# A change to a kernel

A Trainium2 kernel in Tile. Each change is traced through the code before it is run; then its result is given, and at the end why.

## The inputs

From the reference program:

~~~python
D_MODEL = 1024
BATCH = 1
SEQ = 256
DEPTH = 2
GRID_W = 64
CTX_LEN = 256
HEAD_DIM = 64
ROPE_BASE = 10000.0
RMS_EPS = 1e-6
QBLOCK = 128
NEG_INF = -1e30
N_MOD = 6
NA_HEADS = 8
NA_KR = 8
NA_KC = 16
SWA_HEADS = 8
SWA_KV_HEADS = 2
SWA_GROUP = SWA_HEADS // SWA_KV_HEADS
SWA_WINDOW = 128
MLA_HEADS = 8
MLA_Q_RANK = 256
MLA_KV_RANK = 128
MLA_NOPE = 64
MLA_ROPE = 32
MLA_V = 64
DIFF_HEADS = 4
DIFF_QK = 64
DIFF_V = 2 * DIFF_QK
PEER_HEADS = 8
PEER_NKEYS = 128
PEER_EXPERTS = PEER_NKEYS * PEER_NKEYS
PEER_DQ = 256
PEER_TOPK = 16
PEER_TBLOCK = 128
AB_SPLITS = (NA_HEADS * HEAD_DIM,) * 3 + (SWA_HEADS * HEAD_DIM, SWA_KV_HEADS * HEAD_DIM, SWA_KV_HEADS * HEAD_DIM)
AB_IN = sum(AB_SPLITS)
CD_SPLITS = (MLA_Q_RANK, MLA_KV_RANK, MLA_ROPE, DIFF_HEADS * 2 * DIFF_QK, DIFF_HEADS * 2 * DIFF_QK, DIFF_HEADS * DIFF_V)
CD_IN = sum(CD_SPLITS)
MIX_WIDTH = NA_HEADS * HEAD_DIM + SWA_HEADS * HEAD_DIM
kernel_name = 'hybrid_prefix_na_swa_mla_diff_peer'
def setup_inputs(seed: int = 0) -> dict:
    key = jax.random.key(seed)
    ks = iter(jax.random.split(key, 32))
    n_even = (DEPTH + 1) // 2
    n_odd = DEPTH // 2
    def normal(shape, scale):
        return jax.random.normal(next(ks), shape, jnp.float32) * scale
    def gain(shape):
        return 1.0 + 0.02 * jax.random.normal(next(ks), shape, jnp.float32)
    D = D_MODEL
    return {
        'x': normal((BATCH, SEQ, D), 1.0),
        'c': normal((BATCH, D), 1.0),
        'ctx': normal((BATCH, CTX_LEN, D), 1.0),
        'c_ctx': normal((D,), 1.0),
        'ada_w': normal((DEPTH, D, N_MOD * D), 0.5 * D ** -0.5),
        'ada_b': normal((DEPTH, N_MOD * D), 0.02),
        'norm1_g': gain((DEPTH, D)),
        'norm2_g': gain((DEPTH, D)),
        'w_out': normal((DEPTH, MIX_WIDTH, D), MIX_WIDTH ** -0.5),
        'peer_wq': normal((DEPTH, D, PEER_HEADS * PEER_DQ), D ** -0.5),
        'peer_keys': normal((DEPTH, 2, PEER_NKEYS, PEER_DQ // 2), (PEER_DQ // 2) ** -0.5),
        'peer_u': normal((DEPTH, PEER_EXPERTS, D), D ** -0.5),
        'peer_v': normal((DEPTH, PEER_EXPERTS, D), PEER_HEADS ** -0.5),
        'ab_w_in': normal((n_even, D, AB_IN), D ** -0.5),
        'na_rpb': normal((n_even, NA_HEADS, 2 * NA_KR - 1, 2 * NA_KC - 1), 0.2),
        'swa_sink': normal((n_even, SWA_HEADS), 0.5),
        'cd_w_in': normal((n_odd, D, CD_IN), D ** -0.5),
        'mla_q_norm_g': gain((n_odd, MLA_Q_RANK)),
        'mla_w_uq': normal((n_odd, MLA_Q_RANK, MLA_HEADS * (MLA_NOPE + MLA_ROPE)), MLA_Q_RANK ** -0.5),
        'mla_kv_norm_g': gain((n_odd, MLA_KV_RANK)),
        'mla_w_ukv': normal((n_odd, MLA_KV_RANK, MLA_HEADS * (MLA_NOPE + MLA_V)), MLA_KV_RANK ** -0.5),
        'diff_lambda': normal((n_odd, 4, DIFF_QK), 0.1),
        'diff_subln_g': gain((n_odd, DIFF_V)),
        'final_norm_g': gain((D,)),
    }
def setup_inputs(seed=0):
    import zlib
    import numpy as np
    out = dict(_drawn_inputs(seed))
    spreads = {}
    factors = {'norm1_g': 8.0,
     'norm2_g': 4.332,
     'na_rpb': 8.0,
     'swa_sink': 8.0,
     'mla_q_norm_g': 8.0,
     'mla_kv_norm_g': 8.0,
     'diff_subln_g': 8.0,
     'final_norm_g': 2.903}
    for name, (base, spread) in spreads.items():
        noise = np.random.default_rng([zlib.crc32(name.encode()), seed]).standard_normal(out[name].shape)
        drawn = base * np.exp(spread * noise) if base else spread * noise
        out[name] = jnp.asarray(drawn.astype(out[name].dtype))
    for name, factor in factors.items():
        out[name] = (out[name] * factor).astype(out[name].dtype)
    return out
~~~

## The kernel

This version passes the check below. Parts that the changes do not touch are left out, as marked.

~~~python
import math
from contextlib import ExitStack
import numpy as np
import concourse.bass as bass
import concourse.tile as tile
from concourse import mybir
from concourse._compat import with_exitstack
F = mybir.dt.float32
R = mybir.dt.float32r
H = mybir.dt.float16
I32 = mybir.dt.int32
U32 = mybir.dt.uint32
AF = mybir.ActivationFunctionType
OP = mybir.AluOpType
AX = mybir.AxisListType
PSUM = bass.MemoryType.PSUM
DRAM = bass.MemoryType.DRAM
D = 1024
NCH = 128
EPS = 1e-6
NEG = -1e30
FMIN = -3e38
LAM_INIT = 0.8 - 0.6 * math.exp(-0.3)
MLA_SCALE = 96 ** -0.5
LAG = (25, 40)
LATE = 12
RW = 3
ADA_LOAD = 4
EARLY = (1, 1)
AGRP = (2,)
YLAG = (3, 3)
ADA_WAIT = 2
GPIPE = 2
FSTEP = 2
GSCALE = 16384.0
TAIL = (4, 5)
RSTEP = 4
U_AHEAD = (1, 2)
CAND = ((0, 1, 16, 0), (1, 3, 8, 16), (4, 4, 4, 40), (8, 8, 1, 56))
CAND_LO = (0, 16, 24, 32, 40, 44, 48, 52, 56, 57, 58, 59, 60, 61, 62, 63)
PK = {}
# ... lines 42 to 46 left out
PK_W = _o
CK = {}
# ... lines 49 to 52 left out
CK_W = _o
M_BUFS = {
# ... lines 55 to 57 left out
W_BUFS = {"rt": 8, "ijgt": 1, "gl": 1, "stage": 2, "a2": 2}
MAIN = {"v": 3, "vs": 4, "g": 2, "w2": 3}
GAT = {"gr": 6, "hn": 1, "ga": 1, "idx": 1, "ix": 3}
WB = (5, 6)
M_PS = {"s2": 2, "b": 4}
P_PS = {"b": 8}
class Phase:
    def __init__(self, tc, name, bufs, space=None):
        self.stack, self.bufs = ExitStack(), bufs
        kw = {} if space is None else {"space": space}
        self.pool = self.stack.enter_context(tc.tile_pool(name=name, bufs=1, reuse_waits="tile", **kw))
    def t(self, tag, shape, dtype=F, name=None):
        return self.pool.tile(list(shape), dtype, name=name or tag, tag=tag, bufs=self.bufs[tag])
    def close(self):
        self.stack.close()
class Kernel:
    def __init__(self, ctx, tc, A, out, dbg=None):
        self.tc, self.nc, self.A, self.out, self.dbg = tc, tc.nc, A, out, dbg or {}
        self.cp = ctx.enter_context(tc.tile_pool(name="consts", bufs=1))
        self.hp = ctx.enter_context(tc.tile_pool(name="hpool", bufs=2))
        self.wp = ctx.enter_context(tc.tile_pool(name="wpool", bufs=1))
        self.dp = ctx.enter_context(tc.tile_pool(name="dram", bufs=1, space=DRAM))
    def const(self, shape, dtype=F, name="c"):
        return self.cp.tile(shape, dtype, name=name, tag=name, bufs=1)
    def small(self, shape, name):
        return self.cp.tile(shape, F, name=name, tag="small", bufs=32)
    def wraw_t(self):
        return self.wp.tile([128, 1024], F, name="w", tag="w", bufs=WB[0])
    def wsp_t(self):
        return self.wp.tile([128, 1024], R, name="ws", tag="ws", bufs=WB[1])
    def hpair(self):
        return (self.hp.tile([128, 8, 512], R, name="hh", tag="H"), self.hp.tile([128, 8, 512], R, name="hl", tag="H"))
    def ps(self, shape=(128, 512)):
        return self.pq.t("b", shape, name="p")
    def show(self, name, ap, dst=None):
        if name in self.dbg:
            d = self.dbg[name]
            self.nc.sync.dma_start(dst(d) if dst else d, ap)
    def pk(self, n):
        o, w = PK[n]
        return self.pkt[:, o:o + w]
    def ck(self, n):
        o, w = CK[n]
        return self.ckt[:, o:o + w]
    def start_weights(self):
        A = self.A
        q = []
        for v in (0, 1):
            q += self.ada_specs(0, v)
        q += [(("win", b), A["ab_in"][b], 1024, True) for b in range(14)]
        q += [(("av", b), A["ab_v"][b], 1024, True) for b in range(4)]
        for v in (2, 3, 4):
            q += self.ada_specs(0, v)
        q += [(("wout0", b), A["w_out"][0, b], 1024, True) for b in range(8)]
        q += self.ada_specs(0, 5)
        q += [(("wq0", b), A["wq"][0, b], 1024, True) for b in range(16)]
        for v in (0, 1):
            q += self.ada_specs(1, v)
        self.w1_at = len(q)
        q += self.ada_specs(1, 2)
        q += [(("ckv", b), A["cd_ckv"][b], 768, True) for b in range(4)]
        q += [(("cdin", b), A["cd_in"][b], 1024, True) for b in range(9)]
        q += [(("dv", b), A["cd_v"][b], 1024, True) for b in range(4)]
        q += [(("uq", 0), A["uq_n"], 1024, True), (("uq", 1), A["uq_r"], 512, True), (("ukv", 0), A["ukv"], 1024, True)]
        for v in (3, 4):
            q += self.ada_specs(1, v)
        q += [(("wout1", b), A["w_out"][1, b], 1024, True) for b in range(8)]
        q += self.ada_specs(1, 5)
        q += [(("wq1", b), A["wq"][1, b], 1024, True) for b in range(16)]
        self.wq_, self.wl, self.wsp, self.wt = q, 0, 0, 0
        self.wraw, self.whi = {}, {}
        self.w_end = self.w1_at
    def ada_specs(self, l, v):
        return [(("ada", l, b), self.A["ada_w"][l, b], 1024, False) for b in range(8 * v, 8 * v + 8)]
    def w_load(self, upto):
        while self.wl < min(upto, self.w_end):
            key, ap, w, split = self.wq_[self.wl]
            t = self.wraw_t()
            self.nc.sync.dma_start(t[:, :w], ap)
            self.wraw[self.wl] = t
            self.wl += 1
    def split(self, raw, hi, lo):
        self.nc.scalar.copy(hi, raw)
        self.nc.vector.tensor_tensor(lo, raw, hi.bitcast(F), op=OP.subtract)
    def w_split(self, upto):
        while self.wsp < min(upto, self.w_end):
            key, ap, w, split = self.wq_[self.wsp]
            if split:
                t = self.wraw.pop(self.wsp)
                h, o = self.wsp_t(), self.wsp_t()
                self.split(t[:, :w], h[:, :w], o[:, :w])
                self.whi[self.wsp] = (h, o)
            self.wsp += 1
    def take(self, key, load=4, split=1):
        i = self.wt
        assert self.wq_[i][0] == key, (self.wq_[i][0], key)
        self.w_load(i + 1 + load)
        self.w_split(i + 1 + split)
        self.wt += 1
        return self.whi.pop(i) if i in self.whi else self.wraw.pop(i)
    def mm3(self, out, lh, ll, rh, rl, start, stop):
        m = self.nc.tensor.matmul
        m(out, lh, rh, start=start, stop=False)
        m(out, lh, rl, start=False, stop=False)
        m(out, ll, rh, start=False, stop=stop)
    def proj_t(self, key, hh, hl, c=512, **kw):
        wh, wl = self.take(key, **kw)
        p = self.ps()
        for k in range(8):
            b = slice(k * 128, (k + 1) * 128)
            self.mm3(p[:, :c], wh[:, b], wl[:, b], hh[:, k, :c], hl[:, k, :c], k == 0, k == 7)
        return p
    def proj_n(self, name, hh, hl, width, nt=4):
        ps = [self.ps() for _ in range(nt)]
        for b in range(4):
            wh, wl = self.take((name, b))
            for q in range(2):
                c = slice(q * width, (q + 1) * width)
                for t in range(nt):
                    tt = slice(t * 128, (t + 1) * 128)
                    self.mm3(ps[t][:, :width], hh[:, 2 * b + q, tt], hl[:, 2 * b + q, tt],
                             wh[:, c], wl[:, c], b == 0 and q == 0, b == 3 and q == 1)
        return ps
    def transpose(self, out, x):
        self.nc.tensor.transpose(out, x, self.ck("ident"))
    def ada(self, l, v, pool):
        nc = self.nc
        gate = v in (2, 5)
        if not gate:
            o = self.mod[l, v] = self.const([128, 8, 2], name=f"mod{l}{v}")
        for half in range(2):
            n = 2 * v + half
            cols = slice(n * 512, n * 512 + 512)
            bt = pool.t("a2", [128, 512], name="bt")
            nc.gpsimd.memset(bt, 0.0)
            nc.sync.dma_start(bt[0:2, :], self.A["ada_b"][l, cols].partition_broadcast(2))
            rt = pool.t("a2", [128, 512], name="ar")
            p = self.ps()
            for b in range(4):
                w = self.take(("ada", l, 4 * n + b), load=ADA_LOAD)
                for q in range(2):
                    for j in range(4):
                        k = 2 * j + q
                        nc.tensor.matmul(p[32 * j:32 * j + 32, b * 128:(b + 1) * 128], self.cs[:, k, :],
                                         w[:, k * 128:(k + 1) * 128], start=(q == 0), stop=(q == 1),
                                         tile_position=(0, 32 * j))
                if b % 2:
                    yield
            nc.vector.tensor_tensor(rt, p, bt, op=OP.add)
            for _ in range(ADA_WAIT):
                yield
            if gate:
                for s in range(2 if l == 0 else 1):
                    g = pool.t("a2", [128, 512], name="gbo")
                    p = self.ps()
                    nc.tensor.matmul(p, self.ck("selb")[:, s * 128:(s + 1) * 128], rt, start=True, stop=True)
                    nc.scalar.copy(g, p)
                    nc.sync.dma_start(self.gb[l, v // 3, s][:, half * 512:half * 512 + 512], g)
                    yield
                continue
            p = self.ps([128, 8])
            for k in range(4):
                nc.tensor.matmul(p[:, 2 * k:2 * k + 2], rt[:, k * 128:(k + 1) * 128], self.ck("sel"),
                                 start=True, stop=True)
            oh = o[:, half * 4:half * 4 + 4, :]
            ph = p.rearrange("p (k s) -> p k s", s=2)
            if v in (0, 3):
                nc.vector.tensor_copy(oh, ph)
            else:
                g = self.pk("n%d_%d" % (1 if v == 1 else 2, l))[:, half * 4:half * 4 + 4]
                nc.vector.scalar_tensor_tensor(oh, ph, 1.0, g[:, :, None].to_broadcast([128, 4, 2]), op0=OP.add,
                                               op1=OP.mult)
            yield
    def rstd(self, ss, n, width):
        nc = self.nc
        m = self.small([128, n], "rsm")
        nc.vector.tensor_scalar(m, ss, 1.0 / width, EPS, op0=OP.mult, op1=OP.add)
        o = self.small([128, n], "rso")
        nc.gpsimd.tensor_tensor(o, m, self.mhalf[:, :n], op=OP.pow)
        return o
    def norm_mod(self, xs, l, vsh, vsc, filler=()):
        nc = self.nc
        T = len(xs)
        xn = []
        for t, x in enumerate(xs):
            ss = self.small([128, 1], "ss")
            n = self.m.t("q4", [128, 1024], name="xn")
            nc.scalar.activation(n, x, AF.Square, accum_out=ss)
            rs = self.rstd(ss, 1, D)
            nc.vector.tensor_scalar(n, x, rs, None, op0=OP.mult)
            xn.append(n)
        for _ in filler:
            pass
        hh, hl = self.hpair()
        sh, sc = self.mod[l, vsh], self.mod[l, vsc]
        for k in range(8):
            p = self.ps()
            for t in range(T):
                self.transpose(p[:, t * 128:(t + 1) * 128], xn[t][:, k * 128:(k + 1) * 128])
            fu = self.m.t("h2", [128, 512], name="fu")
            for s in range(T // 2):
                c = slice(s * 256, s * 256 + 256)
                nc.scalar.activation(hh[:, k, c], p[:, c], AF.Identity, bias=sh[:, k, s:s + 1],
                                     scale=sc[:, k, s:s + 1])
                nc.vector.tensor_scalar(fu[:, c], p[:, c], sc[:, k, s:s + 1], sh[:, k, s:s + 1],
                                        op0=OP.mult, op1=OP.add)
            c = slice(0, T * 128)
            nc.vector.tensor_tensor(hl[:, k, c], fu[:, c], hh[:, k, c].bitcast(F), op=OP.subtract)
        return hh, hl
    def rope(self, x, p, perm, cos, sin, n):
        self.nc.scalar.copy(x[:, :n], p[:, :n])
        self.rope_end()
        self.roping = (x, perm, cos, sin)
    def rope_end(self):
        nc = self.nc
        if self.roping is None:
            return
        x, perm, cos, sin = self.roping
        self.roping = None
        p2 = self.ps([128, 256])
        nc.tensor.matmul(p2, perm, x[:, :256], start=True, stop=True)
        t = self.m.t("h2", [128, 256], name="rt")
        nc.vector.tensor_tensor(t, p2, sin, op=OP.mult)
        nc.vector.tensor_tensor(x[:, :256], x[:, :256], cos, op=OP.mult)
        nc.vector.tensor_tensor(x[:, :256], x[:, :256], t, op=OP.add)
    def out_proj(self, l, yh, yl, src, T):
        nc = self.nc
        gs, xs = [], []
        for t in range(T):
            x = self.m.t("q4", [128, 1024], name="x")
            nc.sync.dma_start(x, src[t])
            xs.append(x)
        for s in range(T // 2):
            g = self.m.t("g4", [128, 1024], name="gb")
            nc.sync.dma_start(g, self.gb[l, 0, s])
            gs.append(g)
        for half in range(2):
            c = slice(half * 512, half * 512 + 512)
            ps = [self.ps() for _ in range(T)]
            for b in range(4):
                wh, wl = self.take(("wout%d" % l, half * 4 + b))
                for q in range(2):
                    wc = slice(q * 512, q * 512 + 512)
                    for t in range(T):
                        tt = slice(t * 128, (t + 1) * 128)
                        self.mm3(ps[t], yh[:, 2 * b + q, tt], yl[:, 2 * b + q, tt], wh[:, wc],
                                 wl[:, wc], b == 0 and q == 0, b == 3 and q == 1)
            for t in range(T):
                tmp = self.m.t("h2", [128, 512], name="yt")
                nc.vector.tensor_tensor(tmp, ps[t], gs[t // 2][:, c], op=OP.mult)
                nc.vector.tensor_tensor(xs[t][:, c], xs[t][:, c], tmp, op=OP.add)
        return xs
    def probs1(self, P, S, scale, sink=None, bias=None):
        nc = self.nc
        mx = self.small([128, 2], "mx")
        if bias is not None:
            for s in range(2):
                nc.vector.tensor_tensor_reduce(P[:, s], S[:, s], bias[s], 1.0, FMIN, OP.add, OP.max, mx[:, s:s + 1])
            src = P
        else:
            nc.vector.tensor_reduce(mx, S, axis=AX.X, op=OP.max)
            src = S
        nm = self.small([128, 2], "nm")
        nc.vector.tensor_scalar(nm, mx, -scale, None, op0=OP.mult)
        if sink is not None:
            nc.vector.tensor_tensor(nm, nm, sink, op=OP.min)
        sm = self.small([128, 4], "sm")
        for s in range(2):
            nc.scalar.activation(P[:, s], src[:, s], AF.Exp, bias=nm[:, s:s + 1], scale=scale,
                                 accum_out=sm[:, s:s + 1])
        if sink is not None:
            d = self.small([128, 2], "dsk")
            nc.vector.tensor_tensor(d, nm, sink, op=OP.subtract)
            nc.scalar.activation(sm[:, 2:4], d, AF.Exp)
        return sm
    def probs2(self, sm, sink):
        nc = self.nc
        if sink is not None:
            nc.vector.tensor_tensor(sm[:, 0:2], sm[:, 0:2], sm[:, 2:4], op=OP.add)
        rc = self.small([128, 2], "rc")
        nc.vector.reciprocal(rc, sm[:, 0:2])
        return rc
    def flip(self, x, nk, eng):
        p = self.ps([128, nk, 128])
        for k in range(nk):
            self.transpose(p[:, k, :], x[:, k * 128:(k + 1) * 128])
        t = self.m.t("PT", [128, nk, 128])
        if eng:
            self.nc.vector.tensor_copy(t, p)
        else:
            self.nc.scalar.copy(t, p)
        return t
    def mixer0(self, xs):
        nc = self.nc
        A = self.A
        hh, hl = self.norm_mod(xs, 0, 0, 1)
        self.show("h0", hh.bitcast(F))
        rp = self.m.t("rp", [128, 4, 256])
        nc.sync.dma_start(rp, A["rope"])
        mask = self.m.t("mask", [128, 2, 512])
        nc.sync.dma_start(mask, A["swamask"])
        qk = []
        for b in range(13):
            if b % 2 == 0:
                pair = self.m.t("q4", [128, 2, 512], name="qk")
            p = self.proj_t(("win", b), hh, hl)
            x = pair[:, b % 2, :]
            if b >= 8:
                self.rope(x, p, self.ck("r64"), rp[:, 0, :], rp[:, 1, :], 512)
            else:
                nc.scalar.copy(x, p)
            qk.append(x)
        p = self.proj_t(("win", 13), hh, hl)
        bvt = self.m.t("h2", [128, 512], name="bvt")
        nc.scalar.copy(bvt, p)
# ... lines 373 to 382 left out
        def fill():
            for v in (2, 3, 4):
                yield from self.ada(0, v, self.m)
        filler = fill()
        def unit_s(kind, c, qs, ctx):
            qT = qk[c] if kind == "a" else qk[8 + c]
            kT = qk[4 + c] if kind == "a" else qk[12]
            k0 = 256 if ctx else 0
            S = self.pq.t("s2", [128, 2, 512])
            for s in range(2):
                nc.tensor.matmul(S[:, s, k0:512], qT[64 * s:64 * s + 64, qs * 128:qs * 128 + 128],
                                 kT[64 * s:64 * s + 64, k0:512], start=True, stop=True, tile_position=(64 * s, 0))
            return S[:, :, k0:512]
        def unit_p(kind, c, qs, ctx, S):
            P = self.m.t("P", [128, 2, 512])[:, :, :256 if ctx else 512]
# ... lines 398 to 408 left out
        def unit_n(kind, c, qs, ctx, P, sm, sink):
            rc = self.probs2(sm, sink)
            for s in range(2):
                nc.vector.tensor_scalar(P[:, s], P[:, s], rc[:, s:s + 1], None, op0=OP.mult)
            return P
        def unit_y(kind, c, qs, ctx, P):
            nk = 2 if ctx else 4
            y = self.ps([128, 128])
            PT = [self.flip(P[:, s], nk, s) for s in range(2)]
# ... lines 418 to 430 left out
        S, P, N = {}, {}, {}
        for i in range(n + YLAG[0]):
            if i < n:
                S[i] = unit_s(*units[i])
            next(filler, None)
            if 0 <= i - 1 < n:
                P[i - 1] = unit_p(*units[i - 1], S.pop(i - 1))
            if 0 <= i - 2 < n:
                N[i - 2] = unit_n(*units[i - 2], *P.pop(i - 2))
            if 0 <= i - YLAG[0] < n:
                unit_y(*units[i - YLAG[0]], N.pop(i - YLAG[0]))
        for _ in filler:
            pass
        return self.out_proj(0, yh, yl, A["x"], 4)
    def mixer1(self, xs):
        nc = self.nc
        A = self.A
        hh, hl = self.norm_mod(xs, 1, 0, 1, self.ada(1, 2, self.m))
        rp = self.m.t("rp", [128, 4, 256])
        nc.sync.dma_start(rp, A["rope"])
        lam = self.lam
        r64 = (self.ck("r64"), rp[:, 0, :], rp[:, 1, :])
        r32 = (self.ck("r32"), rp[:, 2, :], rp[:, 3, :])
        ckv = self.proj_n("ckv", hh, hl, 384)
        nat = []
        for t in range(4):
            x = self.m.t("h2", [128, 384], name="nat")
            p = ckv[t]
            j = self.m.t("h2", [128, 384], name="j")
            ss = self.small([128, 2], "css")
            if t < 2:
                nc.scalar.activation(j[:, :256], p[:, :256], AF.Square, accum_out=ss[:, 0:1])
                rq = self.rstd(ss[:, 0:1], 1, 256)
                nc.vector.tensor_scalar(x[:, :256], p[:, :256], rq, None, op0=OP.mult)
            nc.scalar.activation(j[:, 256:], p[:, 256:384], AF.Square, accum_out=ss[:, 1:2])
            rk = self.rstd(ss[:, 1:2], 1, 128)
            nc.vector.tensor_scalar(x[:, 256:], p[:, 256:384], rk, None, op0=OP.mult)
            nat.append(x)
        qnh = self.m.t("h2", [128, 2, 256], R, name="qnh")
        qnl = self.m.t("h2", [128, 2, 256], R, name="qnl")
        kvh = self.m.t("h2", [128, 512], R, name="kvh")
        kvl = self.m.t("h2", [128, 512], R, name="kvl")
        qf = self.m.t("h2", [128, 2, 256], name="qf")
        kf = self.m.t("h2", [128, 512], name="kf")
        p = self.ps([128, 2, 256])
        for k in range(2):
# ... lines 477 to 484 left out
        for t in range(4):
            self.transpose(p[:, t * 128:(t + 1) * 128], nat[t][:, 256:])
        g = self.pk("kvn")
        nc.scalar.activation(kvh, p, AF.Copy, scale=g)
        nc.vector.tensor_scalar(kf, p, g, None, op0=OP.mult)
        nc.vector.tensor_tensor(kvl, kf, kvh.bitcast(F), op=OP.subtract)
        kr = self.m.t("h2", [128, 512], name="kr")
        self.rope(kr, self.proj_t(("cdin", 0), hh, hl), *r32, 512)
        dq, dk = [], []
        for b in range(4):
            if b % 2 == 0:
                pair = self.m.t("h2", [128, 2, 256], name="dqp")
            x = pair[:, b % 2, :]
            self.rope(x, self.proj_t(("cdin", 1 + b), hh, hl, c=256), *r64, 256)
            dq.append(x)
        for b in range(4):
            if b % 2 == 0:
                pair = self.m.t("q4", [128, 2, 512], name="dkp")
            x = pair[:, b % 2, :]
            self.rope(x, self.proj_t(("cdin", 5 + b), hh, hl), *r64, 512)
            dk.append(x)
        dv = [self.m.t("q4", [128, 2, 512], name="dv") for _ in range(2)]
        for t, p in enumerate(self.proj_n("dv", hh, hl, 512)):
            self.rope_end()
            nc.scalar.copy(dv[t // 2][:, t % 2, :], p)
        wh, wl = self.take(("uq", 0))
# ... lines 511 to 521 left out
        wh, wl = self.take(("uq", 1))
# ... lines 523 to 532 left out
        wh, wl = self.take(("ukv", 0))
        kn = []
        for b in range(4):
            if b % 2 == 0:
                pair = self.m.t("q4", [128, 2, 512], name="knp")
            p = self.ps()
            c = slice(b * 128, b * 128 + 128)
            self.mm3(p, wh[:, c], wl[:, c], kvh, kvl, True, True)
            nc.scalar.copy(pair[:, b % 2, :], p)
            self.rope_end()
            kn.append(pair[:, b % 2, :])
        vv = [self.m.t("q4", [128, 2, 512], name="vv") for _ in range(2)]
        for t in range(4):
            p = self.ps()
            tt = slice(t * 128, t * 128 + 128)
            self.mm3(p, kvh[:, tt], kvl[:, tt], wh[:, 512:], wl[:, 512:], True, True)
            nc.scalar.copy(vv[t // 2][:, t % 2, :], p)
        yh, yl = self.hpair()
        def fill():
            for v in (3, 4):
                yield from self.ada(1, v, self.m)
        filler = fill()
        def unit_s(kind, c, qs):
            S = self.pq.t("s2", [128, 2, 512])
            q = slice(qs * 128, qs * 128 + 128)
            for s in range(2):
                h = slice(64 * s, 64 * s + 64)
                a, b = (qn, kn) if kind == "c" else (dq, dk)
                nc.tensor.matmul(S[:, s, :], a[c][h, q], b[c][h, :], start=True, stop=kind == "d",
                                 tile_position=(64 * s, 0))
            if kind == "c":
                for s in range(2):
                    hd = 2 * c + s
                    b = 32 * (hd % 4)
                    nc.tensor.matmul(S[:, s, :], qr[hd // 4][b:b + 32, q], kr[b:b + 32, :], start=False, stop=True,
                                     tile_position=(b, 0))
            return S
        def unit_p(kind, c, qs, S):
            P = self.m.t("P", [128, 2, 512])
            return P, self.probs1(P, S, MLA_SCALE if kind == "c" else 0.125)
        def unit_n(kind, c, qs, P, sm):
            rc = self.probs2(sm, None)
            nc.vector.tensor_scalar(P[:, 0], P[:, 0], rc[:, 0:1], None, op0=OP.mult)
            if kind == "c":
                nc.vector.tensor_scalar(P[:, 1], P[:, 1], rc[:, 1:2], None, op0=OP.mult)
                return [P[:, 0], P[:, 1]]
            nc.vector.tensor_tensor(rc[:, 1:2], rc[:, 1:2], self.nlam, op=OP.mult)
            nc.vector.scalar_tensor_tensor(P[:, 0], P[:, 1], rc[:, 1:2], P[:, 0], op0=OP.mult, op1=OP.add)
            return [P[:, 0]]
        def unit_y(kind, c, qs, P):
            PT = [self.flip(x, 4, i) for i, x in enumerate(P)]
# ... lines 584 to 610 left out
        S, P, N = {}, {}, {}
# ... lines 612 to 622 left out
        for _ in filler:
# ... lines 624 to 637 left out
    def route_scores(self, l, T, nd, hh, hl):
        nc = self.nc
        kt = self.wn.t("rt", [128, 2, 128], name="kt")
        nc.sync.dma_start(kt, self.A["keys"][l])
        sv = [self.wn.t("rt", [128, 2, 2, 16, 16], name="sv") for _ in range(nd)]
        sd = self.dp.tile([128, 16, 128], F, name="sd") if T > nd else None
        qs = {}
        c = T * 128
        ready = {}
        def project(b):
            p = self.proj_t(("wq%d" % l, b), hh, hl, c=c)
            q = self.wn.t("rt", [128, 512], name="q")
            nc.scalar.copy(q[:, :c], p[:, :c])
            qs[b] = q
        def scores(b):
            q = qs.pop(b)
            p = self.ps([128, 4, 128])
            for t in range(T):
                nc.tensor.matmul(p[:, t, :], q[:, t * 128:(t + 1) * 128], kt[:, b % 2, :], start=True, stop=True)
            s = self.wn.t("rt", [128, 2, 4, 128], name="sc")
            nc.scalar.copy(s[:, 0, :T, :], p[:, :T, :])
            if T > nd:
                nc.sync.dma_start(sd[:, b, :], s[:, 0, nd, :])
            ready[b] = s
        def top(b):
            s = ready.pop(b)
            self.top16([x[:, 0, 0, b, :] for x in sv], [x[:, 0, 1, b, :].bitcast(U32) for x in sv],
                       [s[:, 0, t, :] for t in range(nd)], [s[:, 1, t, :] for t in range(nd)])
        routes = [self.route(x, lambda n, s, d=F: self.wn.t("rt", s, d, name=n)) for x in sv]
        for b in range(18):
            if b == 10:
                for r in routes[:EARLY[l]]:
                    next(r)
            if b < 16:
                project(b)
            if 0 <= b - 1 < 16:
                scores(b - 1)
            if 0 <= b - 2 < 16:
                top(b - 2)
        return routes, sd
# ... lines 678 to 741 left out
    def gates(self, go, ti, G):
# ... lines 743 to 753 left out
        def bc(w, c):
            return t[:, w, c:c + 8].rearrange("p (g c) -> p g c", c=2)[:, :, None, :].to_broadcast(og)
# ... lines 756 to 772 left out
        def product():
            n, oh, og_ = pend.pop(0)
            part, q = n // 4, n % 4
            if q == 0:
                stages[part] = self.wn.t("stage", [128, 128, 32])
            stage = stages[part]
            for half in range(2):
                p = self.ps([128, 4, 128])
                for k in range(4):
                    for w in range(2):
                        g, b = half * 2 + k // 2, k % 2
                        nc.tensor.matmul(p[:, k, :], oh[:, 0, g, :, b], og_[:, w, g, :, b], start=(w == 0),
                                         stop=(w == 1))
                c4 = q * 8 + half * 4
                nc.scalar.activation(stage[:, :, c4:c4 + 4].rearrange("p i t -> p t i"), p, AF.Copy,
                                     scale=1.0 / GSCALE)
            if q == 3:
                for c in range(2):
                    nc.sync.dma_start(G[16 * c:16 * c + 16, :, 4 * ti + part, :, :].rearrange("c p i t -> p c (i t)"),
                                      stage[:, 64 * c:64 * c + 64, :].rearrange("p (c i) t -> p c (i t)", i=4))
        for n in range(16 + GPIPE):
            if n < 16:
                build(n)
            yield
            if n >= GPIPE:
                product()
            yield
    def peer(self, l, xs, hh, hl, nd):
        nc = self.nc
        A = self.A
        T = len(xs)
        TD = nd * 128
        lag = LAG[l]
        c = slice(0, TD)
        self.xd = self.dp.tile([4, 128, 1024], F, name="xd%d" % l)
        for t in range(T):
            nc.sync.dma_start(self.xd[t], xs[t])
        self.m.close()
        self.pq.close()
        self.pq = Phase(self.tc, "pp%d" % l, P_PS, PSUM)
        rg = Phase(self.tc, "ring%d" % l, {"ring": lag + 2})
        self.wn = Phase(self.tc, "win%d" % l, W_BUFS)
        routes, sd = self.route_scores(l, T, nd, hh, hl)
        G = self.dp.tile([32, 128, 4 * nd, 4, 32], F, name="G%d" % l)
        self.rt = []
        ustr, usp, useen, vstr, gstr, ring = {}, {}, set(), {}, {}, {}
        def load_u(i):
            if i < NCH and i not in useen:
                useen.add(i)
                ustr[i] = self.wraw_t()
                nc.sync.dma_start(ustr[i], A["uT"][l, i].rearrange("p k e -> p (k e)"))
        def split_u(i):
            if i < NCH and i not in usp:
                h, o = self.wsp_t(), self.wsp_t()
                self.split(ustr.pop(i), h, o)
                usp[i] = (h, o)
        def achunk(i):
# ... lines 830 to 835 left out
            for k in range(8):
                b = slice(k * 128, (k + 1) * 128)
                self.mm3(p[:, c], uh[:, b], ul[:, b], hh[:, k, c], hl[:, k, c], k == 0, k == 7)
            ring[i] = rg.t("ring", [128, TD])
            nc.scalar.activation(ring[i], p[:, c], AF.Gelu)
        def prologue():
            for _ in routes[0]:
                yield RW
            for t in range(nd):
                nxt = routes[t + 1] if t + 1 < nd else None
                for n, _ in enumerate(self.gates(self.rt[t], t, G)):
                    yield 1
                    if nxt and n % RSTEP == RSTEP - 1 and next(nxt, True) is None:
                        yield RW
                if nxt:
                    for _ in nxt:
                        yield RW
        def fill():
            if l == 0:
                for v in (0, 1):
                    yield from self.ada(1, v, self.wn)
        filler = fill()
        i = 0
        tot = (6 * nd - EARLY[l]) * RW + nd * (32 + 2 * GPIPE)
        done = 0
        for n, w in enumerate(prologue()):
            done += w
            if n % FSTEP == 0:
                next(filler, None)
            while i < lag and i * tot < done * (lag - TAIL[l]):
                achunk(i)
                i += 1
        while i < lag:
            achunk(i)
            i += 1
        for _ in filler:
            pass
        self.wn.close()
        mn = Phase(self.tc, "main%d" % l, {**MAIN, **(GAT if T > nd else {})})
# ... lines 875 to 889 left out
            def al(n, s, d=F):
                return mn.t("gr", s, d, name=n)
# ... lines 892 to 906 left out
        def gather(n0, n1, after=None):
# ... lines 908 to 930 left out
        def load_v(i):
            if i < NCH:
                vstr[i] = mn.t("v", [128, 1024])
                nc.sync.dma_start(vstr[i], A["v"][l, i * 128:(i + 1) * 128, :])
        def split_v(i):
            if i < NCH:
                h, o = mn.t("vs", [128, 1024], R), mn.t("vs", [128, 1024], R)
                self.split(vstr[i], h, o)
                vstr[i] = (h, o)
        def load_g(i):
            if i < 32:
                gstr[i] = mn.t("g", [128, 4 * nd, 4, 32])
                nc.sync.dma_start(gstr[i], G[i])
# ... lines 944 to 957 left out
        def fchunk(i):
            vh, vl = vstr.pop(i)
            w = wts.pop(i)
            for t in range(nd):
                wh, wl = w[:, 0, t * 128:(t + 1) * 128], w[:, 1, t * 128:(t + 1) * 128]
                for half in range(2):
                    b = slice(half * 512, half * 512 + 512)
                    self.mm3(fps[t][half], wh, wl, vh[:, b], vl[:, b], i == 0, i == NCH - 1)
        NGB = 5
        lt = late() if T > nd else None
        def pace(j):
            def at(i):
                return i + min(i, NCH - lag)
            return min(256, -(-256 * (at(j + 1) - at(LATE)) // (at(NCH - 3) - at(LATE))))
# ... lines 972 to 977 left out
        for j in range(NCH):
# ... lines 979 to 991 left out
            fchunk(j)
        mn.close()
        rg.close()
        return [fps[t] if t < nd else [acc[:, 0:512], acc[:, 512:1024]] for t in range(T)]
    def residual(self, l, f):
        nc = self.nc
        T = len(f)
        self.m = Phase(self.tc, "mix%d" % (l + 1), M_BUFS[1])
        xs = []
        for t in range(T):
            x = self.m.t("q4", [128, 1024], name="x")
            nc.sync.dma_start(x, self.xd[t])
            xs.append(x)
        gs = []
        for s in range((T + 1) // 2):
            g = self.m.t("g4", [128, 1024], name="gb")
            nc.sync.dma_start(g, self.gb[l, 1, s])
            gs.append(g)
        for t in range(T):
            for half in range(2):
                b = slice(half * 512, half * 512 + 512)
                tmp = self.m.t("h2", [128, 512], name="ft")
                nc.vector.tensor_tensor(tmp, f[t][half], gs[t // 2][:, b], op=OP.mult)
                nc.vector.tensor_tensor(xs[t][:, b], xs[t][:, b], tmp, op=OP.add)
            if l == 0:
                nc.sync.dma_start(self.xd[t], xs[t])
        self.pq.close()
        self.pq = Phase(self.tc, "pm%d" % (l + 1), M_PS, PSUM)
        return xs
    def run(self):
        nc = self.nc
        A = self.A
        self.mod = {}
        self.roping = None
        self.gb = self.dp.tile([2, 2, 2, 128, 1024], F, name="gb")
        self.pkt = self.const([128, PK_W], name="pk")
        self.m = Phase(self.tc, "mix0", M_BUFS[0])
        self.pq = Phase(self.tc, "pm0", M_PS, PSUM)
        nc.sync.dma_start(self.pkt, A["pk"])
        self.start_weights()
        xs = []
        for t in range(4):
            x = self.m.t("q4", [128, 1024], name="x")
            nc.sync.dma_start(x, A["x"][t])
            xs.append(x)
        self.ckt = self.const([128, CK_W], name="ck")
        nc.sync.dma_start(self.ckt, A["ck"])
        self.w_load(5)
        self.cs = self.const([128, 8, 32], name="cs")
        nc.vector.memset(self.cs, 0.0)
        nc.scalar.activation(self.cs[:, :, 0:2], self.pk("c").rearrange("p (k s) -> p k s", s=2), AF.Silu)
        self.mhalf = self.const([128, 8], name="mhalf")
        nc.vector.memset(self.mhalf, -0.5)
# ... lines 1045 to 1058 left out
        nc.vector.tensor_tensor(lv, la[:, 0::2], la[:, 1::2], op=OP.mult)
        on = self.m.t("h2", [128, 128], name="on")
        nc.vector.memset(on, 1.0)
        p = self.ps([128, 2])
        nc.tensor.matmul(p, on, lv, start=True, stop=True)
        le = self.const([128, 2], name="le")
        nc.scalar.activation(le, p, AF.Exp)
        self.lam = self.const([128, 1], name="lamv")
        nc.vector.tensor_tensor(self.lam, le[:, 0:1], le[:, 1:2], op=OP.subtract)
        self.nlam = self.const([128, 1], name="nlam")
        nc.vector.tensor_scalar(self.nlam, self.lam, LAM_INIT, -1.0, op0=OP.add, op1=OP.mult)
        self.subg = self.const([128, 1], name="subg")
        nc.vector.tensor_scalar(self.subg, self.pk("sub"), 1.0 - LAM_INIT, None, op0=OP.mult)
        for v in (0, 1):
            for _ in self.ada(0, v, self.m):
                pass
        xs = self.mixer0(xs)
        for t in range(4):
            self.show("x10", xs[t], lambda d: d[t])
        hh, hl = self.norm_mod(xs, 0, 3, 4, self.ada(0, 5, self.m))
        f = self.peer(0, xs, hh, hl, 3)
        xs = self.residual(0, f)
        for t in range(4):
            self.show("x20", xs[t], lambda d: d[t])
        self.w_end = len(self.wq_)
        xs = self.mixer1(xs)
        for t in range(2):
            self.show("x11", xs[t], lambda d: d[t])
        hh, hl = self.norm_mod(xs, 1, 3, 4, self.ada(1, 5, self.m))
        f = self.peer(1, xs, hh, hl, 2)
        xs = self.residual(1, f)
        fg = self.m.t("q4", [128, 1024], name="fg")
        nc.sync.dma_start(fg, A["fg"].partition_broadcast(128))
        for t in range(2):
            ss = self.small([128, 1], "fss")
            o = self.m.t("q4", [128, 1024], name="o")
            nc.scalar.activation(o, xs[t], AF.Square, accum_out=ss)
            rs = self.rstd(ss, 1, D)
            nc.vector.scalar_tensor_tensor(o, xs[t], rs, fg, op0=OP.mult, op1=OP.mult)
            nc.sync.dma_start(self.out[t], o)
        self.pq.close()
        self.m.close()
@with_exitstack
def trunk(ctx: ExitStack, tc: tile.TileContext, A, out, dbg=None):
    Kernel(ctx, tc, A, out, dbg).run()
def rope_table(dim):
    half = dim // 4
    t = np.arange(256)
    freq = np.float32(10000.0) ** (-np.arange(half, dtype=np.float32) / np.float32(half))
    c, s = [], []
    for pos in (t // 64, t % 64):
        ang = pos.astype(np.float32)[None, :] * freq.astype(np.float32)[:, None]
        for _ in range(2):
            c.append(np.cos(ang.astype(np.float32)))
            s.append(np.sin(ang.astype(np.float32)))
    return np.concatenate(c, 0).astype(np.float32), np.concatenate(s, 0).astype(np.float32)
def rope_perm(dim):
    q = dim // 4
    m = np.zeros((128, 128), np.float32)
    for base in range(0, 128, 2 * q):
        for k in range(q):
            m[base + q + k, base + k] = -1.0
            m[base + k, base + q + k] = 1.0
    return m
def col_blocks(w):
    k, n = w.shape
    return np.ascontiguousarray(w.reshape(8, 128, n // 128, 128).transpose(2, 1, 0, 3)).reshape(n // 128, 128, 1024)
def row_pairs(w):
    k, n = w.shape
    return np.ascontiguousarray(w.reshape(4, 2, 128, n).transpose(0, 2, 1, 3)).reshape(4, 128, 2 * n)
def layout(x, c, ctx, c_ctx, ada_w, ada_b, norm1_g, norm2_g, w_out, peer_wq, peer_keys, peer_u, peer_v,
# ... lines 1130 to 1136 left out
    def put(n, a):
        o, w = PK[n]
        pk[:a.shape[0], o:o + w] = a
# ... lines 1140 to 1150 left out
    def putc(n, a):
        o, w = CK[n]
        ck[:, o:o + w] = a
# ... lines 1154 to 1164 left out
    z["rope"] = np.stack([np.tile(c64, (2, 1)), np.tile(s64, (2, 1)), np.tile(c32, (4, 1)), np.tile(s32, (4, 1))], 1)
# ... lines 1166 to 1187 left out
    z["cd_in"] = col_blocks(np.concatenate([np.tile(w[:, 384:416], (1, 4)), w[:, 416:1440]], 1))
# ... lines 1189 to 1208 left out
def kernel(**inputs):
# ... lines 1210 to 1213 left out
    arrays, A = {}, {}
    for n, a in z.items():
        arrays["in_" + n] = a
        A[n] = nc.dram_tensor("in_" + n, a.shape, F, kind="ExternalInput").ap()
    out = nc.dram_tensor("out", (2, 128, D), F, kind="ExternalOutput").ap()
# ... lines 1219 to 1223 left out
~~~

## The check

Each version is built for the chip and then run in the instruction-level simulator with its race detector on. The run must end, and the outputs must be finite and agree with the reference within bounds. A version can fail by a data race, a semaphore race, a deadlock, NaN or inf, wrong values, a read of memory that it has not written, or a refusal by the build. The simulator fills memory that was never written with NaN and refuses most reads of bytes that still belong to an earlier tile. Tile gives a tile its slot at its first write; tiles of one tag take their slots in the order in which the code first writes them, while other ready work may be reordered; a deadlock over slots is found when the kernel is built.

## Change 1, to the kernel above

~~~diff
--- before.py
+++ after.py
@@ -26,7 +26,9 @@
 LATE = 12
 RW = 3
 ADA_LOAD = 4
+AV1 = 2
 EARLY = (1, 1)
+KLAG = 1
 AGRP = (2,)
 YLAG = (3, 3)
 ADA_WAIT = 2
@@ -109,20 +111,19 @@
         for v in (2, 3, 4):
             q += self.ada_specs(0, v)
         q += [(("wout0", b), A["w_out"][0, b], 1024, True) for b in range(8)]
+        q += [(("wq0", b), A["wq"][0, b], 1024, True) for b in range(16)]
         q += self.ada_specs(0, 5)
-        q += [(("wq0", b), A["wq"][0, b], 1024, True) for b in range(16)]
-        for v in (0, 1):
+        for v in range(AV1):
             q += self.ada_specs(1, v)
         self.w1_at = len(q)
-        q += self.ada_specs(1, 2)
+        q += [(("cdin", 0), A["cd_in"][0], 1024, True)]
         q += [(("ckv", b), A["cd_ckv"][b], 768, True) for b in range(4)]
-        q += [(("cdin", b), A["cd_in"][b], 1024, True) for b in range(9)]
+        q += [(("cdin", b), A["cd_in"][b], 1024, True) for b in range(1, 9)]
         q += [(("dv", b), A["cd_v"][b], 1024, True) for b in range(4)]
         q += [(("uq", 0), A["uq_n"], 1024, True), (("uq", 1), A["uq_r"], 512, True), (("ukv", 0), A["ukv"], 1024, True)]
-        for v in (3, 4):
+        for v in range(AV1, 6):
             q += self.ada_specs(1, v)
         q += [(("wout1", b), A["w_out"][1, b], 1024, True) for b in range(8)]
-        q += self.ada_specs(1, 5)
         q += [(("wq1", b), A["wq"][1, b], 1024, True) for b in range(16)]
         self.wq_, self.wl, self.wsp, self.wt = q, 0, 0, 0
         self.wraw, self.whi = {}, {}
@@ -161,6 +162,8 @@
         m(out, lh, rl, start=False, stop=False)
         m(out, ll, rh, start=False, stop=stop)
     def proj_t(self, key, hh, hl, c=512, **kw):
+        if key in self.pre:
+            return self.pre.pop(key)
         wh, wl = self.take(key, **kw)
         p = self.ps()
         for k in range(8):
@@ -235,34 +238,50 @@
         o = self.small([128, n], "rso")
         nc.gpsimd.tensor_tensor(o, m, self.mhalf[:, :n], op=OP.pow)
         return o
-    def norm_mod(self, xs, l, vsh, vsc, filler=()):
+    def squares(self, x, half, ss):
+        j = self.m.t("h2", [128, 512], name="sq")
+        self.nc.scalar.activation(j, x[:, half * 512:half * 512 + 512], AF.Square, accum_out=ss[:, half:half + 1])
+    def rstd2(self, ss):
+        s = self.small([128, 1], "ss1")
+        self.nc.vector.tensor_tensor(s, ss[:, 0:1], ss[:, 1:2], op=OP.add)
+        return self.rstd(s, 1, D)
+    def norm_mod(self, xs, sq, l, vsh, vsc, keys):
         nc = self.nc
         T = len(xs)
+        c = slice(0, T * 128)
         xn = []
-        for t, x in enumerate(xs):
-            ss = self.small([128, 1], "ss")
+        for x, ss in zip(xs, sq):
             n = self.m.t("q4", [128, 1024], name="xn")
-            nc.scalar.activation(n, x, AF.Square, accum_out=ss)
-            rs = self.rstd(ss, 1, D)
+            rs = self.rstd2(ss)
             nc.vector.tensor_scalar(n, x, rs, None, op0=OP.mult)
             xn.append(n)
-        for _ in filler:
-            pass
         hh, hl = self.hpair()
         sh, sc = self.mod[l, vsh], self.mod[l, vsc]
+        ws = []
+        for key in keys:
+            ws.append(self.take(key))
+        ps = [self.ps() for _ in keys]
+        def project(k):
+            b = slice(k * 128, (k + 1) * 128)
+            for (wh, wl), p in zip(ws, ps):
+                self.mm3(p[:, c], wh[:, b], wl[:, b], hh[:, k, c], hl[:, k, c], k == 0, k == 7)
         for k in range(8):
             p = self.ps()
             for t in range(T):
                 self.transpose(p[:, t * 128:(t + 1) * 128], xn[t][:, k * 128:(k + 1) * 128])
             fu = self.m.t("h2", [128, 512], name="fu")
             for s in range(T // 2):
-                c = slice(s * 256, s * 256 + 256)
-                nc.scalar.activation(hh[:, k, c], p[:, c], AF.Identity, bias=sh[:, k, s:s + 1],
+                cs = slice(s * 256, s * 256 + 256)
+                nc.scalar.activation(hh[:, k, cs], p[:, cs], AF.Identity, bias=sh[:, k, s:s + 1],
                                      scale=sc[:, k, s:s + 1])
-                nc.vector.tensor_scalar(fu[:, c], p[:, c], sc[:, k, s:s + 1], sh[:, k, s:s + 1],
+                nc.vector.tensor_scalar(fu[:, cs], p[:, cs], sc[:, k, s:s + 1], sh[:, k, s:s + 1],
                                         op0=OP.mult, op1=OP.add)
-            c = slice(0, T * 128)
             nc.vector.tensor_tensor(hl[:, k, c], fu[:, c], hh[:, k, c].bitcast(F), op=OP.subtract)
+            if k >= KLAG:
+                project(k - KLAG)
+        for k in range(8 - KLAG, 8):
+            project(k)
+        self.pre = dict(zip(keys, ps))
         return hh, hl
     def rope(self, x, p, perm, cos, sin, n):
         self.nc.scalar.copy(x[:, :n], p[:, :n])
@@ -283,6 +302,7 @@
     def out_proj(self, l, yh, yl, src, T):
         nc = self.nc
         gs, xs = [], []
+        sq = [self.small([128, 2], "sq") for _ in range(T)]
         for t in range(T):
             x = self.m.t("q4", [128, 1024], name="x")
             nc.sync.dma_start(x, src[t])
@@ -306,7 +326,8 @@
                 tmp = self.m.t("h2", [128, 512], name="yt")
                 nc.vector.tensor_tensor(tmp, ps[t], gs[t // 2][:, c], op=OP.mult)
                 nc.vector.tensor_tensor(xs[t][:, c], xs[t][:, c], tmp, op=OP.add)
-        return xs
+                self.squares(xs[t], half, sq[t])
+        return xs, sq
     def probs1(self, P, S, scale, sink=None, bias=None):
         nc = self.nc
         mx = self.small([128, 2], "mx")
@@ -347,10 +368,10 @@
         else:
             self.nc.scalar.copy(t, p)
         return t
-    def mixer0(self, xs):
+    def mixer0(self, xs, sq):
         nc = self.nc
         A = self.A
-        hh, hl = self.norm_mod(xs, 0, 0, 1)
+        hh, hl = self.norm_mod(xs, sq, 0, 0, 1, [("win", 0), ("win", 1)])
         self.show("h0", hh.bitcast(F))
         rp = self.m.t("rp", [128, 4, 256])
         nc.sync.dma_start(rp, A["rope"])
@@ -442,15 +463,17 @@
         for _ in filler:
             pass
         return self.out_proj(0, yh, yl, A["x"], 4)
-    def mixer1(self, xs):
+    def mixer1(self, xs, sq):
         nc = self.nc
         A = self.A
-        hh, hl = self.norm_mod(xs, 1, 0, 1, self.ada(1, 2, self.m))
+        hh, hl = self.norm_mod(xs, sq, 1, 0, 1, [("cdin", 0)])
         rp = self.m.t("rp", [128, 4, 256])
         nc.sync.dma_start(rp, A["rope"])
         lam = self.lam
         r64 = (self.ck("r64"), rp[:, 0, :], rp[:, 1, :])
         r32 = (self.ck("r32"), rp[:, 2, :], rp[:, 3, :])
+        kr = self.m.t("h2", [128, 512], name="kr")
+        self.rope(kr, self.proj_t(("cdin", 0), hh, hl), *r32, 512)
         ckv = self.proj_n("ckv", hh, hl, 384)
         nat = []
         for t in range(4):
@@ -466,6 +489,7 @@
             rk = self.rstd(ss[:, 1:2], 1, 128)
             nc.vector.tensor_scalar(x[:, 256:], p[:, 256:384], rk, None, op0=OP.mult)
             nat.append(x)
+            self.rope_end()
         qnh = self.m.t("h2", [128, 2, 256], R, name="qnh")
         qnl = self.m.t("h2", [128, 2, 256], R, name="qnl")
         kvh = self.m.t("h2", [128, 512], R, name="kvh")
@@ -488,8 +512,6 @@
         nc.scalar.activation(kvh, p, AF.Copy, scale=g)
         nc.vector.tensor_scalar(kf, p, g, None, op0=OP.mult)
         nc.vector.tensor_tensor(kvl, kf, kvh.bitcast(F), op=OP.subtract)
-        kr = self.m.t("h2", [128, 512], name="kr")
-        self.rope(kr, self.proj_t(("cdin", 0), hh, hl), *r32, 512)
         dq, dk = [], []
         for b in range(4):
             if b % 2 == 0:
@@ -549,7 +571,7 @@
             nc.scalar.copy(vv[t // 2][:, t % 2, :], p)
         yh, yl = self.hpair()
         def fill():
-            for v in (3, 4):
+            for v in range(AV1, 6):
                 yield from self.ada(1, v, self.m)
         filler = fill()
         def unit_s(kind, c, qs):
@@ -797,7 +819,7 @@
             if n >= GPIPE:
                 product()
             yield
-    def peer(self, l, xs, hh, hl, nd):
+    def peer(self, l, xs, sq, nd):
         nc = self.nc
         A = self.A
         T = len(xs)
@@ -807,9 +829,10 @@
         self.xd = self.dp.tile([4, 128, 1024], F, name="xd%d" % l)
         for t in range(T):
             nc.sync.dma_start(self.xd[t], xs[t])
-        self.m.close()
         self.pq.close()
         self.pq = Phase(self.tc, "pp%d" % l, P_PS, PSUM)
+        hh, hl = self.norm_mod(xs, sq, l, 3, 4, [("wq%d" % l, 0), ("wq%d" % l, 1)])
+        self.m.close()
         rg = Phase(self.tc, "ring%d" % l, {"ring": lag + 2})
         self.wn = Phase(self.tc, "win%d" % l, W_BUFS)
         routes, sd = self.route_scores(l, T, nd, hh, hl)
@@ -852,7 +875,8 @@
                         yield RW
         def fill():
             if l == 0:
-                for v in (0, 1):
+                yield from self.ada(0, 5, self.wn)
+                for v in range(AV1):
                     yield from self.ada(1, v, self.wn)
         filler = fill()
         i = 0
@@ -996,6 +1020,7 @@
     def residual(self, l, f):
         nc = self.nc
         T = len(f)
+        sq = [self.small([128, 2], "sq") for _ in range(T)]
         self.m = Phase(self.tc, "mix%d" % (l + 1), M_BUFS[1])
         xs = []
         for t in range(T):
@@ -1013,16 +1038,17 @@
                 tmp = self.m.t("h2", [128, 512], name="ft")
                 nc.vector.tensor_tensor(tmp, f[t][half], gs[t // 2][:, b], op=OP.mult)
                 nc.vector.tensor_tensor(xs[t][:, b], xs[t][:, b], tmp, op=OP.add)
+                self.squares(xs[t], half, sq[t])
             if l == 0:
                 nc.sync.dma_start(self.xd[t], xs[t])
         self.pq.close()
         self.pq = Phase(self.tc, "pm%d" % (l + 1), M_PS, PSUM)
-        return xs
+        return xs, sq
     def run(self):
         nc = self.nc
         A = self.A
         self.mod = {}
-        self.roping = None
+        self.roping, self.pre = None, {}
         self.gb = self.dp.tile([2, 2, 2, 128, 1024], F, name="gb")
         self.pkt = self.const([128, PK_W], name="pk")
         self.m = Phase(self.tc, "mix0", M_BUFS[0])
@@ -1072,28 +1098,29 @@
         for v in (0, 1):
             for _ in self.ada(0, v, self.m):
                 pass
-        xs = self.mixer0(xs)
+        sq = []
+        for x in xs:
+            sq.append(self.small([128, 2], "sq"))
+            for half in range(2):
+                self.squares(x, half, sq[-1])
+        xs, sq = self.mixer0(xs, sq)
         for t in range(4):
             self.show("x10", xs[t], lambda d: d[t])
-        hh, hl = self.norm_mod(xs, 0, 3, 4, self.ada(0, 5, self.m))
-        f = self.peer(0, xs, hh, hl, 3)
-        xs = self.residual(0, f)
+        f = self.peer(0, xs, sq, 3)
+        xs, sq = self.residual(0, f)
         for t in range(4):
             self.show("x20", xs[t], lambda d: d[t])
         self.w_end = len(self.wq_)
-        xs = self.mixer1(xs)
+        xs, sq = self.mixer1(xs, sq)
         for t in range(2):
             self.show("x11", xs[t], lambda d: d[t])
-        hh, hl = self.norm_mod(xs, 1, 3, 4, self.ada(1, 5, self.m))
-        f = self.peer(1, xs, hh, hl, 2)
-        xs = self.residual(1, f)
+        f = self.peer(1, xs, sq, 2)
+        xs, sq = self.residual(1, f)
         fg = self.m.t("q4", [128, 1024], name="fg")
         nc.sync.dma_start(fg, A["fg"].partition_broadcast(128))
         for t in range(2):
-            ss = self.small([128, 1], "fss")
             o = self.m.t("q4", [128, 1024], name="o")
-            nc.scalar.activation(o, xs[t], AF.Square, accum_out=ss)
-            rs = self.rstd(ss, 1, D)
+            rs = self.rstd2(sq[t])
             nc.vector.scalar_tensor_tensor(o, xs[t], rs, fg, op0=OP.mult, op1=OP.mult)
             nc.sync.dma_start(self.out[t], o)
         self.pq.close()
~~~

### Trace

1. Hunks in order.
 - Constants `AV1 = 2`, `KLAG = 1`.
 - `start_weights`: `wq0` moves before `ada(0,5)`; `cdin 0` moves before `ckv`; `ada(1,2..5)` becomes one run after `ukv`.
 - `proj_t`: returns a PSUM tile from `self.pre` when the key is there.
 - `squares`, `rstd2`: tag `h2` scratch, tag `small` sums.
 - `norm_mod`: takes sums and keys, holds projection banks (tag `b`) and split weights (tag `ws`).
 - `out_proj`, `residual`: `sq` tiles and half-row squares.
 - `mixer0`, `mixer1`: new arguments; `kr` is made before `ckv`; `rope_end` in the `nat` loop; filler over v = 2..5.
 - `peer`: `norm_mod` runs after the PSUM pool swap and before `self.m.close()`; `ada(0,5)` runs in the window pool.
 - `run`: initial squares, changed tuples, final norm from `sq`.

2. Does every `take` meet `self.wq_[i][0] == key`? Layer 0: `run` takes ada v=0,1. `norm_mod` takes `win 0`, `win 1`; the loop `for b in range(13)` gets b=0,1 from `pre` and takes from 2, then 13. The `av` consumer is in left-out lines and is unchanged. The filler takes ada 2,3,4, then `wout0` 0..7. `peer` takes `wq0` 0,1, `route_scores` takes 2..15, and the filler takes ada(0,5), then ada(1,0), ada(1,1). That is the new queue up to `w1_at`.

3. Layer 1: `norm_mod` takes `cdin 0`, `proj_n` takes `ckv` 0..3, then `cdin 1` to `cdin 8`, `dv`, `uq 0`, `uq 1`, `ukv`. The filler `range(2, 6)` takes ada(1,2..5), `out_proj` takes `wout1`, and `peer` takes `wq1`. The order agrees. `w_end` is opened before `mixer1`, and no layer-0 take goes past `w1_at`.

4. Do six `ws` slots hold what `norm_mod` keeps? `take(("win",0))` calls `w_split(i+2)`: win0 and win1 are split, four tiles. `take(("win",1))` splits win2: six tiles, and `WB[1]` is 6. No further take occurs until all eight `project` calls are written. `take(("win",2))` then needs a pair for win3, and pairs 0 and 1 have had their last matmul. `wq` behaves the same; at that point the older `wout` pairs are finished by earlier matmuls that do not need the new pairs. One key in `mixer1` needs four tiles. The count is tight but has no cycle.

5. Raw `w` slots: five. `take(win0)` asks for win0..win4, five tiles. `take(win1)` asks for win5, and win0's raw has been read by its split. In the layer-0 prologue, ada loads share `w` with `load_u`. After `wq0 15` is taken, four ada tiles are ahead, as many as there were with ada(1,0) following. A load that waits for a slot waits for the matmuls of an ada tile already loaded or for the split of a `uT` tile already loaded; the ada matmuls need `cs` and a PSUM slot, not the later load. The load distances inside `achunk` are left out, but eight more ada tiles of the same form add no new dependency.

6. PSUM in `norm_mod` under `M_PS`: four `b` banks and two 2-bank `s2` tiles make eight. Two projection banks stay open and transposes rotate through the other two. Each projection starts at k=0 in its own bank; k=1 transposes go elsewhere, so no start flag clears the open group's bits. The Trainium skill's PSUM page makes the zero region the written bank and its quadrants, so separate banks protect the sums.

7. Run `KLAG`: k=0 writes hh[0], hl[0] with no projection; k=1 writes slice 1 and projects 0; k=4 projects 3; k=7 projects 6; the tail `range(7, 8)` projects 7 with stop. Each slice is written before it is read. `c` is `T*128`: 512 for T=4, and 256 for T=2, which matches `c = T * 128` in `route_scores`. The renamed `cs` slices keep `c` intact.

8. `pre` tiles live in the current `pq`. In `peer` the old pool is closed and the new one opened before `norm_mod`, so `wq` banks 0 and 1 belong to the pool that `project(0)` and `project(1)` read from. `P_PS` has eight. In `mixer0` the first loop trips copy win0 and win1 out. In `mixer1` `cdin 0` is popped at once and copied to `kr`.

9. Could the early `rope` block `ckv`? `proj_n("ckv")` first writes four `b` tiles; one needs the cdin bank, freed by `scalar.copy` into `kr`. Then `rope_end` at t=0 needs a fifth tile `p2`. Before it in code, `ckv[0]` is read by the squares and both `tensor_scalar` calls, its last readers. None of them waits for `p2`, so that slot frees. At t=1..3 `self.roping` is None.

10. Tag `h2` with `kr` earlier: `M_BUFS` is left out. In the `nat` loop `kr`, four `nat`, one `j` and the rope temporary make 7. Around the q norm, `kr`, four `nat`, and up to `qnh`, `qnl`, `qf` make 8. Later, in printed lines of both orders, `kr`, `qnh`, `qnl`, `kvh`, `kvl`, two `dqp` pairs and a rope temporary also reach 8. The kv tiles first written after the last transposes find `nat` releasable. No larger demand is shown.

11. Who writes `sq`? `squares` writes column `half` for both halves, in `run`, `out_proj` and `residual`, each after the matching x half is final. `rstd2` reads columns 0 and 1, both written. The accumulator output is the row sum of that activation, so the sum equals the earlier 1024-wide one. At most four `sq` tiles live among 32 `small` slots. The `small` add is VectorE on SBUF and the pow is GpSimd on SBUF; both are legal.

12. Modulation and gates: mod(1,0), mod(1,1) come from the layer-0 filler, drained by `for _ in filler` before `wn.close()`. gb[0,1] comes from ada(0,5) in the same filler, read in `residual(0)`. gb[1,0] and gb[1,1] come from the `mixer1` filler, drained before the left-out tail that leads to `out_proj`. mod(1,3), mod(1,4) precede `norm_mod` in `peer`. DRAM tile `gb` is tracked, so write and read are ordered.

13. Does a gate fit in `wn` with `"a2": 2`? `bt` and `rt` take both slots. The first `g` takes `bt`'s slot after the add. The second `g` is written from a matmul that already read `rt`, and may take the slot of the first `g` after its DMA or of `rt`. The next `bt` follows these. No wait points forward. The ada PSUM tile held across yields uses one of eight banks, as ada(1,0) did.

14. Pool lifetimes: `xn`, `fu` live in `self.m`, still open during `norm_mod`; `hh`, `hl` live in `hp`. `self.m` closes before `rg` and `wn` open, so the SBUF peak does not grow; only PSUM was reopened meanwhile. The pair `H` takes over `yh`, `yl` after `out_proj`'s matmuls. The tail of `mixer1` is left out; a direct return of `out_proj`'s result would carry the tuple.

15. Weighing: no printed line gives a certain fault. The riskiest new access is `rope_end`'s `p2` while four `ckv` banks fill tag `b`, closed by `nc.vector.tensor_scalar(x[:, 256:], p[:, 256:384], rk, ...)`, the last read of `ckv[0]` before it. Next is the exact fit of six `ws` tiles. The forecast is that the version will pass; what risk remains lies in the unseen `h2` count and `achunk`.

Verdict before the run: it passes the check (chance of passing: 86 in 100).

### Result

The version passed the check.

## Why change 1 passed

A near version deadlocked:

~~~text
DeadlockException: Deadlock detected!
Tile p_16052 (needed by I-16068, InstMatmult from kernel.py::161) is waiting for a slot of tag 'b' of pool 'pm1' (bufs=4); all of that tag's slots are held by p_15934, p_16049, p_16050, p_16051.
Tile ws_16115 (needed by I-16117, InstTensorCopy from kernel.py::141) is waiting for a slot of tag 'ws' (without tag= or offset=, a tile's tag is its name) of pool 'wpool' (bufs=6); all of that tag's slots are held by ws_15930, ws_15931, ws_16055, ws_16056, ws_16085, ws_16086.
[cut]
~~~

From that version to this one:

~~~diff
--- before.py
+++ after.py
@@ -473,4 +473,6 @@
         r64 = (self.ck("r64"), rp[:, 0, :], rp[:, 1, :])
         r32 = (self.ck("r32"), rp[:, 2, :], rp[:, 3, :])
+        kr = self.m.t("h2", [128, 512], name="kr")
+        self.rope(kr, self.proj_t(("cdin", 0), hh, hl), *r32, 512)
         ckv = self.proj_n("ckv", hh, hl, 384)
         nat = []
@@ -488,4 +490,5 @@
             nc.vector.tensor_scalar(x[:, 256:], p[:, 256:384], rk, None, op0=OP.mult)
             nat.append(x)
+            self.rope_end()
         qnh = self.m.t("h2", [128, 2, 256], R, name="qnh")
         qnl = self.m.t("h2", [128, 2, 256], R, name="qnl")
@@ -510,6 +513,4 @@
         nc.vector.tensor_scalar(kf, p, g, None, op0=OP.mult)
         nc.vector.tensor_tensor(kvl, kf, kvh.bitcast(F), op=OP.subtract)
-        kr = self.m.t("h2", [128, 512], name="kr")
-        self.rope(kr, self.proj_t(("cdin", 0), hh, hl), *r32, 512)
         dq, dk = [], []
         for b in range(4):
~~~

The place most likely to break is tag `b` of pool `pm1`, four banks, around `ps = [self.ps() for _ in range(nt)]` in `proj_n`. `norm_mod` leaves the `("cdin", 0)` projection in one of those banks through `self.pre`. In the near version the only reader, `self.rope(kr, self.proj_t(("cdin", 0), hh, hl), *r32, 512)`, came after `proj_n("ckv", ...)` and after further `self.ps` tiles. The `ckv` projection opens four accumulations, and the copy that frees the `cdin` bank first writes `kr`, a tag `h2` tile that takes its slot after the `nat` tiles, which wait for `ckv`; so five banks were needed. The message shows this: `p_16052` waits while `p_15934` and `p_16049` to `p_16051` hold all four slots; `p_16049` to `p_16052` are the four consecutive tiles of `proj_n`, and `p_15934` is the older `cdin` bank.

The `ws` line follows: each `ckv` weight pair is used by all four row tiles, so pairs stay held while the fourth tile has no bank. `take(("cdin", 0))` splits the `cdin` pair and then the `ckv` 0 pair just before the projection bank is made, so by their numbers `ws_15930` and `ws_15931` are the `ckv` 0 pair. The other four are the pairs of `ckv` 1 and 2, and `ws_16115` belongs to the split for `ckv` 3.

In this version `kr` and its `rope` stand before `proj_n`. `self.nc.scalar.copy(x[:, :n], p[:, :n])` is the last read of the `cdin` bank, and it precedes the fourth `ckv` tile's first write. `rope_end` then sits after the last read of `ckv[0]`, so `p2` finds a bank too. The rule comes from the code's slot counts and the message.

On a chip. No chip run of this version is shown, and a pass in the simulator leaves that open.

The trace in hindsight. The forecast was right. Step 9 decided it: the `cdin` bank is "freed by `scalar.copy` into `kr`" before the fourth `ckv` tile, and `p2` waits only for readers of `ckv[0]`. Step 15 ranked `p2` first; the near version's failure lies one step earlier, at the `cdin` bank, which step 9 also closed.

Step 14 says "`self.m` closes before `rg` and `wn` open, so the SBUF peak does not grow". The order is as the code has it: `self.m.close()` now follows `norm_mod` inside `peer` and still precedes both pools. The peak itself was not summed in the trace.

Steps 5, 10 and 14 rested on left-out lines; the pass settles slots and space for this build.

To carry over. When a projection's PSUM tile is computed early and kept for later, count it with every bank the next code opens at once, and check that its last read does not wait, by data or by the first-write order of a tag, for that code's first write beyond the free slots.
